# A change to a kernel

A Trainium2 kernel in raw Bass. Each change is traced through the code before it is run; then its result is given, and at the end why.

## The inputs

From the reference program:

~~~python
D_MODEL = 1024
BATCH = 1
SEQ = 512
DEPTH = 1
DEC_BATCH = 8
DEC_SEQ = 1
PAST_LEN = 512
PAGE_SIZE = 128
D_MIX = D_MODEL
H_A = 6
DK_A = 64
DV_A = 64
CHUNK_A = 64
H_B = 6
DK_B = 32
DV_B = 64
H_C = 4
DH_C = 64
DILATED_PAIRS = ((128, 1), (512, 4), (2048, 16))
QB_C = 128
QB_B = 128
N_GROUPS = 4
EXPERTS_PER_GROUP = 4
N_EXPERTS = N_GROUPS * EXPERTS_PER_GROUP
TOP_K_IN_GROUP = 2
D_FF_E = 512
PLE_DIM = 256
RMS_EPS = 1e-6
MASK_VALUE = -1e30
COL_SIZES = (H_A * DK_A, H_A * DK_A, H_A * DV_A, H_A * DV_A,
             H_B * 2 * DK_B, H_B * 2 * DK_B, H_B * DV_B,
             H_C * DH_C, H_C * DH_C, H_C * DH_C,
             H_C * DH_C, H_C * DH_C, H_C * DH_C,
             H_C * DH_C, H_C * DH_C, H_C * DH_C)
N_IN = 2 * H_A * DK_A + 2 * H_A * DV_A + 2 * H_B * 2 * DK_B + H_B * DV_B + 3 * len(DILATED_PAIRS) * H_C * DH_C
kernel_name = 'hybrid_hgrn2_diffattn_dilated_hmoe_step'
~~~

The reference program's inputs, by name, type and shape:

~~~text
x_prompt: float32 [1, 512, 1024]
x_sample: float32 [8, 1, 1024]
state_hgrn: float32 [1, 8, 6, 64, 64]
cache_k_diff: float32 [1, 40, 128, 6, 2, 32]
cache_v_diff: float32 [1, 40, 128, 6, 64]
cache_win128: float32 [1, 8, 128, 2, 4, 64]
cache_win512: float32 [1, 8, 512, 2, 4, 64]
cache_win2048: float32 [1, 8, 512, 2, 4, 64]
page_table: int32 [8, 4]
p_prompt: float32 [1, 1, 512, 256]
p_sample: float32 [1, 8, 1, 256]
norm_mix: float32 [1, 1024]
w_in: float32 [1, 1024, 4992]
hgrn_lb_logits: float32 [1, 384]
hgrn_norm: float32 [1, 64]
diff_lambda: float32 [1, 4, 32]
diff_norm: float32 [1, 64]
w_out: float32 [1, 1024, 1024]
norm_ffn: float32 [1, 1024]
router_group_w: float32 [1, 1024, 4]
router_group_b: float32 [1, 4]
router_expert_w: float32 [1, 1024, 16]
router_expert_b: float32 [1, 16]
moe_w_gate: float32 [1, 16, 1024, 512]
moe_w_up: float32 [1, 16, 1024, 512]
moe_w_down: float32 [1, 16, 512, 1024]
norm_ple: float32 [1, 1024]
ple_w_gate: float32 [1, 1024, 1024]
ple_w_proj: float32 [1, 256, 1024]
norm_final: float32 [1024]
~~~

## The kernel

This version passes the check below. Parts that the changes do not touch are left out, as marked.

~~~python
import numpy as np
import concourse.bass as bass
from concourse import mybir
from contextlib import ExitStack
F32 = mybir.dt.float32
BF16 = mybir.dt.bfloat16
I32 = mybir.dt.int32
U8 = mybir.dt.uint8
ALU = mybir.AluOpType
ACT = mybir.ActivationFunctionType
AX = mybir.AxisListType
P = 128
D = 1024
DC = D // P
SEQ = 512
NT = SEQ // P
NS = 8
NTOK = SEQ + NS
N_IN = 4992
# ... lines 20 to 33 left out
NE = 16
# ... lines 35 to 38 left out
MAXT = 2 * NE + 1
JOBS = (3, 3, 3, 4, 3, 3, 3, 3, 3, 2, 2, 2, 2, 2, 2, 2)
# ... lines 41 to 43 left out
RANK_AT = (0, 1, 2, 9, 3, 10, 4, 11, 5, 12, 6, 13, 7, 14, 8, 15)
STEP_JOBS = [JOBS[r] for r in RANK_AT]
BASE = [32 * sum(JOBS[:r]) for r in range(NE + 1)]
# ... lines 47 to 89 left out
    last = {sl: max(u for u in range(len(units)) if units[u][1] == sl) for sl in range(NSLAB)}
# ... lines 91 to 99 left out
    last, summed = unit_marks(units)
# ... lines 101 to 236 left out
def hybrid_kernel(nc, a, o):
    ctx = ExitStack()
    with ctx:
# ... lines 240 to 246 left out
        EXPERT = sb("EXPERT", [P, 2 * CAPW])
# ... lines 248 to 264 left out
        S = EXPERT[:, at0:at0 + SLAB].rearrange("p (c n) -> p c n", c=3)
# ... lines 266 to 279 left out
        dF_ = sb("dF", [P, 6 * SEQ])
        dF = dF_[:].rearrange("p (a c t) -> p a c t", a=2, c=3)
# ... lines 282 to 285 left out
        PT = sb("PT", [P, 2, SEQ])
# ... lines 287 to 295 left out
        gruns = sb("gruns", [P, DC])
        npage = sb("npage", [1, NS * PAGES], I32)
# ... lines 298 to 300 left out
        ps = ctx.enter_context(nc.psum_tensor("ps", [P, 8, 512], F32))
# ... lines 302 to 339 left out
        prodC = [dF_[0:96, b * 256:(b + 1) * 256] for b in range(6)]
        prodC += [EXPERT[0:96, 5 * D + k * 256:5 * D + (k + 1) * 256] for k in range(2)]
        prodD = xT[:].rearrange("p c t -> p (c t)")[:, DC * NTOK - NS * SLAB:].rearrange("p (b n) -> p b n", b=NS)
        ds = EXPERT[:, 2 * DC * SLAB + 12 * SEQ:2 * DC * SLAB + 12 * SEQ + NT * SLAB]
        hms = ds[0:96, 0:12]
        mB = ds[0:96, 16:24]
        hsel = ds[0:32, 32:36]
        mC = ds[0:32, 40:48]
        LD = ds[0:96, 48:56]
        LC = ds[0:32, 64:88].rearrange("p (g b) -> p g b", g=NG)
        st96 = ds[0:96, 96:104]
        st32 = ds[0:32, 112:120]
        anew = ds[0:8, 128:152]
        snd = ds[0:8, 160:172]
        snc = ds[0:8, 176:188].rearrange("p (g h) -> p g h", g=NG)
        MD = ds[0:8, 192:288]
        MC = ds[0:8, 288:384].rearrange("p (g b h) -> p g b h", g=NG, b=NS)
        dcst = ds[0:8, 768:768 + SLAB]
        names = """act_seq dve_seq pool_seq cload nload consts rstd_ok xn_ok xt_pe xt_ok gain_pe gain_ok unit_pe unit_ok outs
# ... lines 359 to 364 left out
            c_ok rank_pe rank_ok list_pe list_ok idxld past tab_rdy xg_idx mx_pe mx_ok sil_ok h_ok ht_pe ht_ok
            yc_ok comb_ok hn_e hn_ok hnt_pe hnt_ok  pg_pe pg_sig po_ok n4_e y_ok pleload  iot pp_t pp_c pp_m pp_o pload
            """.split()
        S_ = {n: sem(n) for n in names}
# ... lines 369 to 373 left out
        xgload = [sem(f"xgload{k}") for k in range(2)]
# ... lines 375 to 389 left out
        dflat = dF_[:]
        wflat = wk[:].rearrange("p a n -> p (a n)")
        xg = [PT[:].rearrange("p a n -> p (a n)"), dflat[:, D:2 * D]]
        xgT = [t_.rearrange("p (c t) -> p c t", c=DC) for t_ in (wflat[:, 2 * D:3 * D], samp_[:, N_IN - D:N_IN])]
# ... lines 394 to 396 left out
        Ub = [wflat[:, k * D:(k + 1) * D] for k in range(3)]
        Urow = [Ub[0], Ub[1], samp_[:, N_IN - D:N_IN], Ub[2], dflat[:, 10 * P:10 * P + D]]
        RT = [aflat[:, k * D:(k + 1) * D].rearrange("p (c t) -> p c t", c=DC) for k in range(4)]
        u2d = dram("u2d", [NTOK, D])
        q_d = dram("q_d", [NS, NQ])
        v_d = dram("v_d", [NS, SLAB])
        Yd = dram("Yd", [BASE[NE] + NE * 64, D])
        off = [0]
        def take(*shape, dt=F32):
            k = int(np.prod(shape))
            v_ = samp_[:, off[0]:off[0] + k]
            off[0] += k
            if dt != F32:
                v_ = v_.bitcast(dt)
            if len(shape) == 2:
                v_ = v_.rearrange("p (a b) -> p a b", a=shape[0])
            return v_
        T5 = NT + 1
        SEQ_T = (0, 1, NT, 2, 3)
        L = take(T5, 20)
        iti = take(P, dt=I32)
        iotaf = take(P)
        erow, jrow, xrow = iotaf[:, 0:NE], iotaf[:, 0:4], iotaf[:, 0:NE + 1]
        tokf, valid = take(T5), take(T5)
        toki = take(T5, dt=I32)
# ... lines 422 to 427 stand in the diff
        krev, key, rnk, capn, over = (take(NE) for _ in range(5))
        beats = take(NE, NE)
        okm = take(T5, NE)
        G = take(T5 * 5, 16).rearrange("p s (e f) -> p s e f", e=4)
        rs, cs = take(T5 * 5, 4), take(T5 * 5, 4)
        eq = [take(T5 * 5, 4) for _ in range(2)]
        ogv = take(T5, 4)
        O12, t12 = take(2 * T5, NE), take(2 * T5, NE)
        C = take(T5 * NE // 2, dt=BF16).rearrange("p (i e) -> p i e", i=T5)
        gm, gs, gw, e2, w1, w2 = (take(T5) for _ in range(6))
        t4 = take(T5, 4)
        m12, ek, rk, xk, qk, tk, mk = (take(2 * T5) for _ in range(7))
        q8 = take(2 * T5, 8)
        n8 = take(NE, 8)
        nx, incl, exc = (take(NE) for _ in range(3))
        hot = take(T5 * MAXT, dt=BF16).rearrange("p (m j) -> p m j", m=2 * T5)
        Tsel = take(2 * T5 * MAXT, dt=BF16).rearrange("p (m a j) -> p m a j", m=2 * T5, a=2)
        xcmp = take(NE + 1, NE)
        tabf = take(MAXT)
        tabi = take(MAXT, dt=I32)
        npf = take(2)
        npi = take(2, dt=I32)
# ... lines 450 to 455 stand in the diff
        z0 = 2 * BLOCK
        plp_ = EXPERT[:, z0:z0 + PC * D].rearrange("p (c n) -> p c n", c=PC)
        z0 += PC * D
        prow = [EXPERT[:, z0 + k * PLE:z0 + (k + 1) * PLE] for k in range(T5)]
        z0 += T5 * PLE
        pTt = [EXPERT[:, z0 + k * PLE:z0 + (k + 1) * PLE].rearrange("p (c t) -> p c t", c=PC) for k in range(2)]
        assert z0 + 2 * PLE <= 3 * BLOCK
        q0 = 3 * BLOCK
        nfin = EXPERT[:, q0:q0 + D]
        q0 += D
        hnT = [EXPERT[:, q0 + k * D:q0 + (k + 1) * D].rearrange("p (c t) -> p c t", c=DC) for k in range(2)]
        q0 += 2 * D
        sig = [EXPERT[:, q0 + k * D:q0 + (k + 1) * D] for k in range(2)]
        q0 += 2 * D
        pproj = [EXPERT[:, q0 + k * D:q0 + (k + 1) * D] for k in range(T5)]
        assert q0 + T5 * D <= 6 * BLOCK
        xflat = xT[:].rearrange("p c t -> p (c t)")
        assert off[0] <= N_IN - D
        PTf = PT[:].rearrange("p a n -> p (a n)")
        ybuf = [[aflat[:, k * D:(k + 1) * D] for k in range(2)], [aflat[:, (2 + k) * D:(3 + k) * D] for k in range(2)]]
        UNITS = projection_units()
        NU = len(UNITS)
        LASTU, SUMU = unit_marks(UNITS)
        STEPS = schedule(UNITS)
        QSL = SLAB // 4
# ... lines 481 to 504 left out
        assert all(j == 2 for j in STEP_JOBS[3::2])
        def phases(upto):
            return sum(1 + (j > 2) for j in STEP_JOBS[:upto])
        def phases_in(b, upto):
            return sum(1 + (STEP_JOBS[t] > 2) for t in range(b, upto, 2))
        PHASES = [(t, half) for t in range(STATIC) for half in range(1 + (STEP_JOBS[t] > 2))]
# ... lines 511 to 517 left out
        def width(p):
            step, half = PHASES[p]
            return 256 if half and STEP_JOBS[step] == 3 else 512
        PH1 = phases_in(1, STATIC)
        def stores(step):
            return {2: 2, 3: 6, 4: 4}[STEP_JOBS[step]]
# ... lines 524 to 527 left out
        def f2(ap, n):
            return ap.unsqueeze(2).to_broadcast([ap.shape[0], ap.shape[1], n])
        def f3(ap, n):
            return ap.unsqueeze(3).to_broadcast([ap.shape[0], ap.shape[1], ap.shape[2], n])
# ... lines 532 to 534 left out
        def _(sp):
# ... lines 536 to 584 left out
            def cached(b, kv):
# ... lines 586 to 595 left out
                for j in range(PAGES):
                    page = sp.value_load(npage[0:1, b * PAGES + j:b * PAGES + j + 1], min_val=0, max_val=NPOOL - 1)
                    sp.dma_start(kpage[buf][:, j, :].unsqueeze(1),
                                 pool_[bass.ds(page, 1)].rearrange("o t n -> t o n")).then_inc(ld, 16)
# ... lines 600 to 641 left out
            def load(step, kind, e):
                sp.dma_start(SLOT[slot(step, kind)].rearrange("p (e s n) -> p e s n", e=1, s=(1, 1, 2)[kind]),
                             wsrc[kind][:, e:e + 1] if isinstance(e, int) else wsrc[kind][:, bass.ds(e, 1)]
# ... lines 645 to 655 left out
            for p, i in enumerate(SEQ_T):
                sp.wait_ge(S_["u_ok"], p + 1)
                sp.dma_start(u2d[i * P:i * P + tile_rows(i), :], Urow[p][0:tile_rows(i), :]).then_inc(S_["u_st"], 16)
# ... lines 659 to 674 left out
            with sp.Fori(0, nloop) as i:
                e = sp.value_load(tabi[0:1, bass.ds(i + STATIC, 1)], min_val=0, max_val=NE - 1)
# ... lines 677 to 699 left out
        def _(pool):
            n = [0]
            def seq(ins):
                n[0] += 1
                ins.then_inc(S_["pool_seq"], 1)
                pool.wait_ge(S_["pool_seq"], n[0])
# ... lines 706 to 714 left out
            dist = iT[:, 0, 0:P].bitcast(I32)
            rowi = iT[:, 0, P:2 * P].bitcast(I32)
            coli = iT[:, 0, 2 * P:3 * P].bitcast(I32)
# ... lines 718 to 728 left out
            pool.wait_ge(S_["consts"], 5)
            pool.wait_ge(S_["tab_ok"], 1)
            own = mres[:].rearrange("p (a n) -> p a n", a=2)
            g.affine_select(out=own, in_=own, compare_op=ALU.is_ge, fill=NEG, base=0,
                            pattern=[[0, 2], [-1, P]], channel_multiplier=1).then_inc(S_["consts"], 1)
            pool.dma_start(Yd[BASE[NE]:].rearrange("(j p) n -> p j n", p=P),
                           PT[:].rearrange("p a n -> p (a n)").unsqueeze(1).to_broadcast([P, NE // 2, D])
                           ).then_inc(S_["idxld"], 16)
            for b in range(NS):
                kp, kd, q = kpage[b % 2], kdil[b % 2], qrep[b % 2]
                pool.wait_ge(kvload[b % 2], 16 * (KPER + 1) * (b // 2 + 1))
                g.tensor_tensor(kp, kp, q[:, 0:SLAB].unsqueeze(1).to_broadcast([P, PAGES, SLAB]), ALU.mult)
                g.tensor_tensor(kd[:, 0:2], kd[:, 0:2], q[:, SLAB:SLAB + 512].rearrange("p (g n) -> p g n", g=2), ALU.mult)
                g.tensor_tensor(kd[0:32, 2], kd[0:32, 2], q[0:32, SLAB + 512:NQ], ALU.mult).then_inc(S_["bq_ok"], 1)
            pool.wait_ge(S_["bq_ok"], NS)
            g.memset(ADz, 0.0)
            g.memset(ACz, 0.0).then_inc(S_["bq_ok"], 1)
            pool.wait_ge(S_["dec_done"], 1)
            seq(g.iota(toki, pattern=[[P, T5]], base=0, channel_multiplier=1))
            seq(g.memset(tri, 1.0))
            seq(g.memset(onesb, 1.0))
            seq(g.affine_select(out=tri, in_=tri, compare_op=ALU.is_ge, fill=0.0, base=-1,
                                pattern=[[1, P]], channel_multiplier=-1))
            seq(g.iota(iti, pattern=[[1, P]], base=0, channel_multiplier=0))
            g.memset(L, 0.0).then_inc(S_["iot"], 1)
# ... lines 754 to 775 stand in the diff
            pool.sem_inc(S_["past"], 1)
            for i in range(T5):
                r = tile_rows(i)
                if i >= 2:
                    pool.wait_ge(S_["comb_ok"], i - 1)
                for k in range(2):
                    g.indirect_dma_start(out=ybuf[i % 2][k][0:r, :], out_offset=None, in_=Yd,
                                         in_offset=bass.IndirectOffsetOnAxis(ap=seli[0:r, k * T5 + i:k * T5 + i + 1], axis=0)
                                         ).then_inc(yload[i % 2], 16)
        @block.scalar
        def _(act):
            n = [0]
            s = nc.scalar
            def seq(ins):
                n[0] += 1
                ins.then_inc(S_["act_seq"], 1)
                act.wait_ge(S_["act_seq"], n[0])
            act.dma_start(work2[0:24, 0:P], a["norms"]).then_inc(S_["nload"], 16)
            act.dma_start(work2[24:27, 0:P],
                          a["hgrn_lb_logits"].rearrange("l (c p) -> (l c) p", p=P)).then_inc(S_["nload"], 16)
            s.preload_act_table_set("natural_log_exp_and_others")
            act.wait_ge(S_["row_in"], 1)
            for i in range(NT + 1):
                r = tile_rows(i)
                act.wait_ge(xload[i], 16)
                seq(s.activation(work[0:r, 0:D], XM[0:r, i, :], ACT.Square, accum_out=ssq[0:r, i:i + 1]))
                seq(s.activation(ssq[0:r, i:i + 1], ssq[0:r, i:i + 1], ACT.Ln, bias=epsc[0:r, :], scale=1.0 / D))
                s.activation(rstd[0:r, i:i + 1], ssq[0:r, i:i + 1], ACT.Exp, scale=-0.5).then_inc(S_["rstd_ok"], 1)
            act.dma_start(gruns[:], a["norms"][8:16].rearrange("a (b c) -> (a b) c", c=DC)).then_inc(S_["cload"], 16)
# ... lines 805 to 1049 left out
            def store(p):
                step, half = PHASES[p]
                b, jobs, r = step % 2, STEP_JOBS[step], RANK_AT[step]
# ... lines 1053 to 1072 left out
            with act.Fori(0, nloop) as i:
# ... lines 1074 to 1078 left out
                for hf in range(2):
                    act.dma_start(yrow[bass.ds(i + STATIC, 1)][:, :, hf * 512:(hf + 1) * 512].rearrange("o p n -> p o n"),
                                  yb_[1][64 * hf:64 * hf + 64, 0:512].unsqueeze(1)).then_inc(ystore[1], 16)
# ... lines 1082 to 1119 left out
        def _(dve):
            n = [0]
            v = nc.vector
            def seq(ins):
                n[0] += 1
                ins.then_inc(S_["dve_seq"], 1)
                dve.wait_ge(S_["dve_seq"], n[0])
            v.memset(epsc, EPS).then_inc(S_["row_in"], 1)
            for i in range(NT + 1):
# ... lines 1129 to 1137 left out
                for h in range(2):
                    v.tensor_tensor(xT[:, 4 * h:4 * h + 4, i * P:i * P + r],
                                    ps[:, 2 * (i % 2) + h, :].rearrange("p (c t) -> p c t", c=4)[:, :, 0:r],
                                    f2(gains[:, 4 * h:4 * h + 4], r), ALU.mult).then_inc(S_["xt_ok"], 1)
# ... lines 1142 to 1149 left out
            seq(v.tensor_tensor(rw[:], rw[:], f2(gains[:, 8:16], 20), ALU.mult))
# ... lines 1151 to 1168 left out
            dist = iT[:, 0, 0:P].bitcast(I32)
            rowi = iT[:, 0, P:2 * P].bitcast(I32)
            coli = iT[:, 0, 2 * P:3 * P].bitcast(I32)
            md = iT[:, 1, 0:P].bitcast(I32)
            xr = iT[:, 1, P:2 * P].bitcast(I32)
# ... lines 1174 to 1187 left out
            def act_fn():
# ... lines 1189 to 1191 left out
                v.tensor_tensor(kF, kF, f2(omlb, NTOK), ALU.mult).then_inc(S_["prep_ok"], 1)
# ... lines 1193 to 1211 left out
            def gate_mul():
                dve.wait_ge(S_["row_exp"], 4)
                gt = gT.rearrange("p i n -> p (i n)").rearrange("p (h v) -> p h v", v=64)
                seq(v.tensor_tensor(gt, gt, hg[:].unsqueeze(1).to_broadcast([P, 30, 64]), ALU.mult))
            def lev_d(j):
# ... lines 1217 to 1221 left out
                if N == 1:
                    v.tensor_tensor(out[:, :, 0], b4[:, :, 0], f2(b4[:, :, 0, B - 1], 2 * B),
# ... lines 1224 to 1244 left out
            def lev_cp(i, l):
# ... lines 1246 to 1249 left out
                for e in range(2):
                    att = work2[:, e * SLAB:(e + 1) * SLAB].rearrange("p (c t) -> p c t", c=3)
                    src = ps[:, 2 + 2 * (k % 2) + e, 0:SLAB].rearrange("p (c t) -> p c t", c=3)
                    if l == 0:
                        last = v.tensor_tensor(att, src, ident[:].unsqueeze(1).to_broadcast([P, 3, P]), ALU.mult)
                    else:
                        last = v.copy_predicated(att, lmask[:, l - 1].unsqueeze(1).to_broadcast([P, 3, P]), src)
                last.then_inc(S_["lev_cp"], 1)
                dve.wait_ge(S_["lev_cp"], k + 1)
            def io_a(i):
# ... lines 1260 to 1262 left out
                v.tensor_tensor(work2[:, 1152:1536].rearrange("p (c t) -> p c t", c=3), b,
                                f2(b[:, :, P - 1], P), ALU.subtract).then_inc(S_["io_d"], 1)
# ... lines 1265 to 1271 left out
            def h_state(i):
                dve.wait_ge(S_["h_st_pe"], i + 1)
                src = ps[:, 7, 0:SLAB].rearrange("p (c n) -> p c n", c=3)
                bm = blk[:].unsqueeze(1).to_broadcast([P, 3, P])
                if i:
                    dve.wait_ge(S_["h_out_pe"], i + 1)
                    seq(v.tensor_tensor(Sadd, src, bm, ALU.mult))
                    seq(v.tensor_tensor(S, S, f2(ebl, P), ALU.mult))
# ... lines 1280 to 1313 left out
            def c_pv(n):
# ... lines 1315 to 1332 left out
                seq(v.tensor_tensor(both, both, tot.unsqueeze(1).to_broadcast([P, 2, HC]), ALU.mult))
                out = XM[:, x, 2 * SLAB:D]
                seq(v.tensor_tensor(out.rearrange("p (h d) -> p h d", h=HC), out.rearrange("p (h d) -> p h d", h=HC),
                                    f2(g_[:, HC:2 * HC], 64), ALU.mult))
# ... lines 1337 to 1344 left out
            def dec_new():
# ... lines 1346 to 1359 left out
                seq(v.tensor_tensor(MD.rearrange("p (b r) -> p b r", b=NS), snd.unsqueeze(1).to_broadcast([NS, NS, 12]),
                                    f2(ident[0:NS, 0:NS], 12), ALU.mult))
                for g in range(NG):
                    last = v.tensor_tensor(MC[:, g], snc[:, g].unsqueeze(1).to_broadcast([NS, NS, HC]),
                                           f2(ident[0:NS, 0:NS], HC), ALU.mult)
# ... lines 1365 to 1403 left out
            def dec_v(u):
                b, win = divmod(u, 2)
                dve.wait_ge(S_["pv_pe"], u + 1)
                if win:
                    v.tensor_tensor(prodC[b].rearrange("p (h d) -> p h d", h=HC),
                                    ps[0:96, 1, 0:256].rearrange("p (h d) -> p h d", h=HC),
                                    f2(sel4[0:96, 0:HC], 64), ALU.mult).then_inc(S_["pv_ok"], 1)
                else:
                    v.tensor_tensor(prodD[:, b].rearrange("p (h d) -> p h d", h=HB),
                                    ps[:, 0, 0:SLAB].rearrange("p (h d) -> p h d", h=HB),
                                    f2(sel4[:, 0:HB], 64), ALU.mult).then_inc(S_["pv_ok"], 1)
            def dst_new():
# ... lines 1416 to 1418 left out
                seq(v.tensor_tensor(stK, stK, kF[:, :, SEQ:NTOK].rearrange("p c b -> p b c").unsqueeze(3).to_broadcast(
# ... lines 1420 to 1422 left out
                for c in range(3):
                    seq(v.tensor_tensor(stS[:, :, c], stS[:, :, c], f2(fex[:, c], 64), ALU.mult))
                seq(v.tensor_tensor(Qz, id8.rearrange("p (b e) -> p b e", b=NS).unsqueeze(1).to_broadcast([P, 3, NS, NS]),
                                    qF[:, :, SEQ:NTOK].unsqueeze(3).to_broadcast([P, 3, NS, NS]), ALU.mult))
# ... lines 1427 to 1433 left out
            def dec_out():
                dve.wait_ge(S_["ot_pe"], 2)
                md = dcst[:, 0:SLAB].rearrange("p (h d) -> p h d", h=HB)
                seq(v.tensor_tensor(md, samp[:, 6 * SLAB:7 * SLAB].rearrange("p (h d) -> p h d", h=HB),
                                    f2(anew[:, 0:6], 64), ALU.mult))
# ... lines 1439 to 1441 left out
                for g in range(NG):
                    seq(v.tensor_tensor(dcst[:, 0:256].rearrange("p (h d) -> p h d", h=HC),
                                        samp3[:, g, 2].rearrange("p (h d) -> p h d", h=HC),
                                        f2(anew[:, 8 + 4 * g:12 + 4 * g], 64), ALU.mult))
# ... lines 1446 to 1450 left out
            def ro(i):
# ... lines 1452 to 1460 left out
                X3 = X.rearrange("p (h v) -> p h v", h=12)
                seq(v.tensor_tensor(sq, X, X, ALU.mult))
                v.tensor_reduce(q, sq.rearrange("p (h v) -> p h v", h=12), AX.X, ALU.add).then_inc(S_["ro_sq"], 1)
                dve.wait_ge(S_["ro_e"], i + 1)
                seq(v.tensor_tensor(X3, X3, f2(q, 64), ALU.mult))
                v.tensor_tensor(X[:, 0:SLAB], X[:, 0:SLAB], gT[:, i], ALU.mult)
                v.tensor_tensor(X3[:, 6:12], X3[:, 6:12], dg[:].unsqueeze(1).to_broadcast([P, 6, 64]),
                                ALU.mult).then_inc(S_["ro_ok"], 1)
            def finish(i):
                r = tile_rows(i)
                b = i % 2
                dve.wait_ge(S_["pg_sig"], i + 1)
                if i == 0:
                    dve.wait_ge(S_["pp_o"], T5)
                seq(v.tensor_tensor(sig[b][0:r], sig[b][0:r], pproj[i][0:r], ALU.mult))
                v.tensor_tensor(XM[0:r, i, :], XM[0:r, i, :], sig[b][0:r], ALU.add).then_inc(S_["po_ok"], 1)
            def last_norm(i):
                r = tile_rows(i)
                dve.wait_ge(S_["n4_e"], i + 1)
                dve.wait_ge(S_["pleload"], 32)
                v.scalar_tensor_tensor(out=XM[0:r, i, :], in0=XM[0:r, i, :], scalar=rstd[0:r, i:i + 1],
                                       in1=nfin[0:r, :], op0=ALU.mult, op1=ALU.mult).then_inc(S_["y_ok"], 1)
            does = dict(act_fn=act_fn, log_f=log_f, gate_fn=gate_fn, lev_d=lev_d, lev_q=lev_q, lev_cp=lev_cp, io_a=io_a, io_b=io_b, h_state=h_state,
                        d_s=d_s, d_t=d_t, c_s=c_s, c_pv=c_pv, dec_new=dec_new, dec_q=dec_q, dec_soft=dec_soft, dec_norm=dec_norm, gate_mul=gate_mul,
                        dec_wt=dec_wt, dec_v=dec_v, dst_new=dst_new, dst_o=dst_o, dec_out=dec_out, ro=ro)
# ... lines 1486 to 1491 stand in the diff
            seq(v.tensor_scalar(valid, tokf, float(NTOK), None, ALU.is_lt))
            seq(v.tensor_tensor(tokf, tokf, valid, ALU.mult))
            seq(v.tensor_copy(iti[:, 0:T5], tokf))
            seq(v.tensor_scalar(iti[:, T5:2 * T5], iti[:, 0:T5], P - 1, None, ALU.bitwise_and))
            seq(v.tensor_tensor(iti[:, 0:T5], iti[:, 0:T5], iti[:, T5:2 * T5], ALU.subtract))
            for k in range(2):
                v.tensor_copy(parts[:, k * T5:(k + 1) * T5, 0], iti[:, T5:2 * T5])
                seq(v.tensor_copy(parts[:, k * T5:(k + 1) * T5, 1], iti[:, 0:T5]))
# ... lines 1500 to 1505 stand in the diff
            def residual(p, h):
                i = SEQ_T[p]
                r = tile_rows(i)
                bk = 2 + 2 * (p % 2)
                dve.wait_ge(xload[i], 32)
                dve.wait_ge(S_["wo_pe"], WO_AT[i, h or 0])
                if h is None:
                    for q in range(4):
                        own = slice(q * 256, (q + 1) * 256)
                        last = v.tensor_tensor(XM[0:NS, i, own], XM[0:NS, i, own], ps[32 * q:32 * q + NS, bk, 0:256], ALU.add)
                    last.then_inc(S_["hres_ok"], 1)
                    return
                both = slice(h * 512, (h + 1) * 512)
                src = ps[0:r, bk + h, :]
                ins = v.tensor_tensor(XM[0:r, i, both], XM[0:r, i, both], src, ALU.add)
                if h != 0:
                    ins.then_inc(S_["hres_ok"], 1)
            def half_columns(p):
                r = tile_rows(SEQ_T[p])
                dve.wait_ge(S_["ut_pe"], p + 1)
                if p >= 4:
                    dve.wait_ge(S_["rl_pe"], p - 3)
                v.tensor_copy(RT[p % 4][:, 0:4, 0:r],
                              ps[:, 6, :].rearrange("p (c t) -> p c t", c=4)[:, :, 0:r]).then_inc(S_["ut_ok"], 1)
            def unit_rows(p):
# ... lines 1531 to 1573 left out
            S25 = T5 * 5
            seq(v.tensor_tensor(G, Lv.unsqueeze(2).to_broadcast([P, S25, 4, 4]),
                                Lv.unsqueeze(3).to_broadcast([P, S25, 4, 4]), ALU.is_ge))
            seq(v.tensor_tensor(G, G, before.unsqueeze(1).to_broadcast([P, S25, 4, 4]), ALU.mult))
            v.tensor_reduce(rs, G, AX.X, ALU.add)
            seq(v.tensor_reduce(cs, G.rearrange("p s e f -> p s f e"), AX.X, ALU.add))
            seq(v.tensor_tensor(rs, rs, cs, ALU.subtract))
            for k in range(2):
                last = v.tensor_tensor(eq[k], rs, place[k].unsqueeze(1).to_broadcast([P, S25, 4]), ALU.is_equal)
            seq(last)
            eqv = [e_.rearrange("p (i s) e -> p i s e", i=T5) for e_ in eq]
            seq(v.tensor_tensor(ogv, eqv[0][:, :, 0], f2(valid, 4), ALU.mult))
            for k in range(2):
                last = v.tensor_tensor(O12[:, k * T5:(k + 1) * T5].rearrange("p i (g e) -> p i g e", g=NGRP), eqv[k][:, :, 1:5],
                                       ogv.unsqueeze(3).to_broadcast([P, T5, 4, 4]), ALU.mult)
            seq(last)
            v.tensor_tensor(C, O12[:, 0:T5], O12[:, T5:2 * T5], ALU.add).then_inc(S_["c_ok"], 1)
            gl = L[:, :, 0:4]
            k5 = [P, 2, T5, NE]
            twice = t12.rearrange("p (k i) e -> p k i e", k=2)
            O4 = O12.rearrange("p (k i) e -> p k i e", k=2)
            def pick(out, values):
                seq(v.tensor_tensor(twice, O4, values, ALU.mult))
                seq(v.tensor_reduce(out, t12, AX.X, ALU.add))
            seq(v.tensor_reduce(gm, gl, AX.X, ALU.max))
            v.tensor_tensor(t4, gl, f2(gm, 4), ALU.subtract).then_inc(S_["rt_e"], 1)
# ... lines 1600 to 1607 stand in the diff
            seq(v.tensor_scalar(over, rnk, 8.5, None, ALU.is_lt))
            seq(v.scalar_tensor_tensor(out=capn, in0=rnk, scalar=float(FIXED), in1=over, op0=ALU.is_equal, op1=ALU.add))
# ... lines 1610 to 1615 stand in the diff
            seq(v.tensor_tensor(exc, incl, nx, ALU.subtract))
            seq(v.scalar_tensor_tensor(out=exc, in0=exc, scalar=float(NE - 1), in1=rnk, op0=ALU.add, op1=ALU.subtract))
            pick(rk, okm.unsqueeze(1).to_broadcast(k5))
            seq(v.tensor_tensor(q8, f2(rk, 8), kcon.unsqueeze(1).to_broadcast([P, 2 * T5, 8]), ALU.is_ge))
            seq(v.tensor_reduce(qk, q8, AX.X, ALU.add))
            pick(ek, rnk.unsqueeze(1).unsqueeze(1).to_broadcast(k5))
            v.tensor_scalar(mk, ek, float(FIXED), 32.0, ALU.is_equal, ALU.mult)
            pick(xk, exc.unsqueeze(1).unsqueeze(1).to_broadcast(k5))
            seq(v.tensor_scalar(mk, mk, 96.0, None, ALU.add))
            seq(v.scalar_tensor_tensor(out=rk, in0=qk, scalar=-64.0, in1=rk, op0=ALU.mult, op1=ALU.add))
            seq(v.scalar_tensor_tensor(out=mk, in0=rk, scalar=0.0, in1=mk, op0=ALU.is_lt, op1=ALU.mult))
            seq(v.tensor_tensor(rk, rk, mk, ALU.add))
            seq(v.tensor_scalar(mk, qk, 1.0, None, ALU.min))
            seq(v.tensor_tensor(xk, xk, qk, ALU.add))
            seq(v.tensor_tensor(xk, xk, mk, ALU.mult))
            seq(v.tensor_tensor(tk, xk, ek, ALU.add))
            v.tensor_tensor(Rsel, iotaf.unsqueeze(1).to_broadcast([P, 2 * T5, P]), f2(rk, P), ALU.is_equal)
# ... lines 1633 to 1638 stand in the diff
            seq(v.tensor_tensor(beats, rnk.unsqueeze(1).to_broadcast([P, NE, NE]), f2(erow, NE), ALU.is_equal))
            seq(v.tensor_tensor(beats, beats, erow.unsqueeze(1).to_broadcast([P, NE, NE]), ALU.mult))
# ... lines 1641 to 1648 stand in the diff
            seq(v.tensor_tensor(tk, tk, mk, ALU.min))
            seq(v.tensor_tensor(tk, tk, rk, ALU.add))
            seq(v.tensor_copy(seli, tk))
            v.tensor_copy(npi, npf).then_inc(S_["tab_rdy"], 1)
            dve.wait_ge(S_["gexp"], 2)
            seq(v.tensor_reduce(gs, t4, AX.X, ALU.add))
            seq(v.reciprocal(gw, gs))
            seq(v.tensor_scalar(gs, e2, 1.0, None, ALU.add))
            seq(v.reciprocal(w1, gs))
            seq(v.tensor_tensor(w1, w1, gw, ALU.mult))
# ... lines 1659 to 1668 stand in the diff
                v.tensor_tensor(h, h, ps[64:P, 2 + p % 2, 0:width(p)], ALU.mult).then_inc(S_["h_ok"], 1)
            def result(p):
                step, half = PHASES[p]
                b = step % 2
                dve.wait_ge(dn_pe[b], done(p))
                if p == 0:
                    dve.wait_ge(S_["u_st"], 16 * T5)
# ... lines 1676 to 1682 stand in the diff
                    nxt = PHASES[p][0] + 1
                    front(nxt + 1, nxt % 2, 32 * STEP_JOBS[nxt])
                if p:
                    result(p - 1)
            result(PH - 1)
            with dve.Fori(0, nloop) as i:
                dve.wait_ge(S_["sil_ok"], i + PH + 1)
                v.tensor_tensor(hid[0], hid[0], ps[64:P, 2, :], ALU.mult).then_inc(S_["h_ok"], 1)
                front(i + NE + 1, 1, 64)
                dve.wait_ge(dn_pe[1], i + PH1 + 1)
                dve.wait_ge(ystore[1], i * 32 + STORED[1])
                v.tensor_copy(yb_[1][:, 0:512], ps[:, 5, :]).then_inc(S_["yc_ok"], 1)
            def combine(i):
                r = tile_rows(i)
                dve.wait_ge(yload[i % 2], 32 * (i // 2 + 1))
                seq(v.scalar_tensor_tensor(out=XM[0:r, i, :], in0=ybuf[i % 2][0][0:r, :], scalar=w1[0:r, i:i + 1],
                                           in1=XM[0:r, i, :], op0=ALU.mult, op1=ALU.add))
                v.scalar_tensor_tensor(out=XM[0:r, i, :], in0=ybuf[i % 2][1][0:r, :], scalar=w2[0:r, i:i + 1],
                                       in1=XM[0:r, i, :], op0=ALU.mult, op1=ALU.add).then_inc(S_["comb_ok"], 1)
                dve.wait_ge(S_["hn_e"], i + 1)
                if i == 0:
                    dve.wait_ge(ystore[0], STORED[0])
                    dve.wait_ge(ystore[1], nloop * 32 + STORED[1])
                if i >= 3:
                    dve.wait_ge(S_["hnt_pe"], i - 2)
                v.tensor_scalar(Ub[i % 3][0:r, :], XM[0:r, i, :], rstd[0:r, i:i + 1], None,
                                ALU.mult).then_inc(S_["hn_ok"], 1)
            def gate_columns(i):
# ... lines 1711 to 1716 left out
                v.tensor_tensor(hnT[i % 2][:, :, 0:r], ps[:, 0:2, :].rearrange("p b (c t) -> p (b c) t", c=4)[:, :, 0:r],
                                f2(gains[:, 16:24], r), ALU.mult).then_inc(S_["hnt_ok"], 1)
# ... lines 1719 to 1731 left out
        def _(pe):
# ... lines 1733 to 1774 left out
            def lev_mm(i, l):
# ... lines 1776 to 1786 left out
                for c in range(3):
                    for e in range(2):
                        h = slice(64 * e, 64 * e + 64)
# ... lines 1790 to 1819 left out
            def d_s(n):
# ... lines 1821 to 1829 left out
                for m in range(2):
                    r = slice(64 * e + 32 * m, 64 * e + 32 * m + 32)
# ... lines 1832 to 1859 left out
            def c_s(n):
# ... lines 1861 to 1867 left out
                own = slice(x * P, (x + 1) * P)
                for g in ((1, 2) if kind == "res" else (0,)):
                    for e in range(2):
                        r = slice(64 * e, 64 * e + 64)
# ... lines 1872 to 1952 left out
            def dst_o():
# ... lines 1954 to 1956 left out
                for c in range(3):
                    for b in range(NS):
                        for e in range(2):
                            h = slice(64 * e, 64 * e + 64)
# ... lines 1961 to 2072 left out
            logits(2)
            wout(4, 0)
            columns_of(3)
            wout(4, 1)
            logits(3)
            wout(4, 2)
            columns_of(4)
            logits(4)
            def pcolumns(i):
                r = tile_rows(i)
                if i == 0:
                    pe.wait_ge(S_["pload"], 16 * (T5 + 1))
                if i >= 2:
                    pe.wait_ge(S_["pp_c"], i - 1)
                for c in range(PC):
                    last = t.transpose(ps[:, 2 + i % 2, c * P:c * P + r], prow[i][0:r, c * P:(c + 1) * P], ident[0:r, 0:r])
                last.then_inc(S_["pp_t"], 1)
            def pproducts(i):
                r = tile_rows(i)
                pe.wait_ge(S_["pp_c"], i + 1)
                if i >= 2:
                    pe.wait_ge(S_["pp_o"], i - 1)
                for hf in range(2):
                    for c in range(PC):
                        last = t.matmul(ps[0:r, 4 + 2 * (i % 2) + hf, :], pTt[i % 2][:, c, 0:r],
                                        plp_[:, c, hf * 512:(hf + 1) * 512], start=(c == 0), stop=(c == PC - 1))
# ... lines 2099 to 2115 stand in the diff
                    pe.wait_ge(xgload[b], n_ld)
                for c in range(DC):
                    last = t.transpose(ps[:, c // 4, (c % 4) * P:(c % 4) * P + r], xg[b][0:r].rearrange("t (p c) -> t c p", c=DC)[:, c],
                                       ident[0:r, 0:r])
                last.then_inc(S_["mx_pe"], 1)
            def gate_up(step, half, bank, c0, c1):
                x = xgT[step % 2]
                for c in range(c0, c1):
                    for q in range(4):
                        w = weight(step, q // 2)[:, c, :]
                        if half and STEP_JOBS[step] == 3:
                            last = t.matmul(ps[32 * q:32 * q + 32, bank, 0:256], x[:, c, 64:96],
                                            w[:, 256 * (q % 2):256 * (q % 2) + 256], start=(c == 0), stop=(c == DC - 1))
                        else:
                            at = 64 * half + 32 * (q % 2)
                            last = t.matmul(ps[32 * q:32 * q + 32, bank, :], x[:, c, at:at + 32], w,
                                            start=(c == 0), stop=(c == DC - 1))
                if c1 == DC:
                    last.then_inc(gu_pe[step % 2], 1)
            def gate_up_start(p):
                step, half = PHASES[p]
                if half == 0:
                    pe.wait_ge(S_["mx_ok"], step + 1)
                    for kind in range(2):
                        pe.wait_ge(wload[slot(step, kind)], 16 * uses(step, kind))
                gate_up(step, half, 2 + p % 2, 0, DC // 2)
# ... lines 2142 to 2146 left out
                for f in range(n):
                    last = t.transpose(ps[:, HT_BANK[k], 64 * f:64 * f + 64], h[:, f // 2, f % 2], ident[0:64, 0:64])
                last.then_inc(S_["ht_pe"], 1)
            def hidden(p):
                pe.wait_ge(S_["h_ok"], p + 1)
                columns_of_h(p % 2, width(p) // P)
            def down(step, half, k, f0, f1):
                for f in range(f0, f1):
                    for q in range(4):
                        w = weight(step, 2)[:, f]
                        if half and STEP_JOBS[step] == 3:
                            at = 64 * (f % 2) + 32 * (f // 2)
                            last = t.matmul(ps[32 * q:32 * q + 32, 5 + k, 0:256], hidT[k][:, at:at + 32],
                                            w[:, 256 * q:256 * q + 256], start=(f == 0), stop=(f == FC - 1))
                        else:
                            at, hf = 64 * f + 32 * (q % 2), q // 2
                            last = t.matmul(ps[32 * q:32 * q + 32, 5 + k, :], hidT[k][:, at:at + 32],
                                            w[:, hf * 512:(hf + 1) * 512], start=(f == 0), stop=(f == FC - 1))
                if f1 == FC:
                    last.then_inc(dn_pe[step % 2], 1)
            def down_start(p, f1):
                step, half = PHASES[p]
                pe.wait_ge(S_["ht_ok"], p + 1)
                if half == 0:
                    pe.wait_ge(wload[slot(step, 2)], 16 * uses(step, 2))
# ... lines 2172 to 2179 stand in the diff
                    hidden(p - 1)
                gate_up_rest(p)
                if ends_step(p):
                    nxt = PHASES[p][0] + 1
                    rows(nxt % 2, 32 * STEP_JOBS[nxt], 16 * (nxt // 2 + 1))
                if p:
                    down_start(p - 1, FC if p < PH - 1 else FC // 2)
            hidden(PH - 1)
            step, half = PHASES[PH - 2]
            down(step, half, 0, FC // 2, FC)
            down_start(PH - 1, FC)
            pe.wait_ge(S_["tab_rdy"], 1)
            nloop = pe.value_load(npi[0:1, 0:1], min_val=1, max_val=NE + 1)
            with pe.Fori(0, nloop) as i:
                pe.wait_ge(S_["mx_ok"], i + NE)
                for kind in range(2):
                    pe.wait_ge(wload[slot(STATIC, kind)], i * 16 + 16 * uses(STATIC, kind))
                gate_up(STATIC, 0, 2, 0, DC)
                pe.wait_ge(xgload[1], i * 16 + 16 * (LOOP_AT + 2))
                pe.sem_inc(S_["past"], 1)
                rows(1, 64, None)
                pe.wait_ge(S_["h_ok"], i + PH + 1)
                pe.sem_inc(S_["past"], 1)
                columns_of_h(0, FC)
                pe.wait_ge(S_["yc_ok"], i + PH)
                pe.wait_ge(S_["ht_ok"], i + PH + 1)
# ... lines 2206 to 2273 left out
~~~

## The check

Each version is built for the chip and then run in the instruction-level simulator with its race detector on. The run must end, and the outputs must be finite and agree with the reference within bounds. A version can fail by a data race, a semaphore race, a deadlock, NaN or inf, wrong values, a read of memory that it has not written, or a refusal by the build. The simulator fills memory that was never written with NaN and refuses most reads of bytes that still belong to an earlier tile.

## Change 1, to the kernel above

~~~diff
--- before.py
+++ after.py
@@ -422,6 +422,10 @@
         tri = take(P // 2, dt=BF16)
         onesb = take(P // 2, dt=BF16)
         parts = take(2 * T5, 2)
+        partsb = take(T5, dt=BF16).rearrange("p (i a) -> p i a", i=T5)
+        early = take(P)
+        pos0 = take(T5)
+        idx0 = take(1, dt=I32)
         before = take(4, 4)
         place = [take(4) for _ in range(2)]
         kcon = take(8)
@@ -450,6 +454,7 @@
         seli = take(2 * T5, dt=I32)
         idxall = take(MAXT, dt=I32)
         idxc = [take(1, dt=I32) for _ in range(2)]
+        R0 = dF_[:, 1280:1280 + T5 * P // 2].bitcast(BF16).rearrange("p (m n) -> p m n", m=T5)
         Rsel = dF_[:, 0:T5 * P].bitcast(BF16).rearrange("p (m n) -> p m n", m=2 * T5)
         assert off[0] <= N_IN, off[0]
         ple_ = EXPERT[:, 0:DC * D].rearrange("p (c n) -> p c n", c=DC)
@@ -754,22 +759,25 @@
             pool.wait_ge(S_["idxld"], 16)
             pool.wait_ge(S_["list_ok"], 1)
             pool.wait_ge(S_["u_st"], 16 * T5)
+            g.indirect_dma_start(out=xg[0][0:32 * STEP_JOBS[0]], out_offset=None, in_=u2d,
+                                 in_offset=bass.IndirectOffsetOnAxis(ap=idx0[0:32 * STEP_JOBS[0]], axis=0)).then_inc(xgload[0], 16)
+            pool.wait_ge(S_["list_ok"], 2)
             def gather(j, b, r, count):
                 g.tensor_copy(idxc[b], idxall[:, j]).then_inc(S_["xg_idx"], 1)
                 pool.wait_ge(S_["xg_idx"], count)
                 pool.sem_inc(S_["past"], 1)
                 g.indirect_dma_start(out=xg[b][0:r], out_offset=None, in_=u2d,
                                      in_offset=bass.IndirectOffsetOnAxis(ap=idxc[b][0:r], axis=0)).then_inc(xgload[b], 16)
-            for step in range(NE):
+            for step in range(1, NE):
                 if step >= 2:
                     pool.wait_ge(S_["mx_pe"], step - 1)
                 r = RANK_AT[step]
-                gather(slice(r, r + 1), step % 2, 32 * JOBS[r], step + 1)
+                gather(slice(r, r + 1), step % 2, 32 * JOBS[r], step)
             pool.wait_ge(S_["tab_rdy"], 1)
             nloop = pool.value_load(npi[0:1, 0:1], min_val=1, max_val=NE + 1)
             with pool.Fori(0, nloop) as i:
                 pool.wait_ge(S_["mx_pe"], i + NE)
-                gather(bass.ds(i + NE, 1), 1, 64, i + NE + 1)
+                gather(bass.ds(i + NE, 1), 1, 64, i + NE)
             pool.wait_ge(ystore[0], STORED[0])
             pool.wait_ge(ystore[1], nloop * 32 + STORED[1])
             pool.wait_ge(S_["mx_ok"], nloop + NE)
@@ -1486,6 +1494,10 @@
             for step, *arg in STEPS:
                 if step in does:
                     does[step](*arg)
+            def front(n, b, r):
+                dve.wait_ge(S_["mx_pe"], n)
+                v.tensor_tensor(xgT[b][:, :, 0:r], ps[:, 0:2, :].rearrange("p b (c t) -> p (b c) t", c=4)[:, :, 0:r],
+                                f2(gruns[:], r), ALU.mult).then_inc(S_["mx_ok"], 1)
             dve.wait_ge(S_["iot"], 1)
             seq(v.tensor_copy(iotaf, iti))
             seq(v.tensor_copy(tokf, toki))
@@ -1500,6 +1512,8 @@
             seq(v.tensor_tensor(before, jrow.unsqueeze(1).to_broadcast([P, 4, 4]), f2(jrow, 4), ALU.is_lt))
             seq(v.tensor_scalar(place[0], jrow, -3.0, None, ALU.add))
             seq(v.tensor_scalar(place[1], jrow, -2.0, None, ALU.add))
+            v.tensor_copy(partsb, parts[:, 0:T5])
+            seq(v.tensor_scalar(early, iotaf, -1024.0, None, ALU.add))
             seq(v.tensor_scalar(kcon, iotaf[:, 1:9], 64.0, None, ALU.mult))
             seq(v.tensor_scalar(krev, erow, -1e6, FIXED * 1e6, ALU.mult, ALU.add))
             seq(v.scalar_tensor_tensor(out=krev, in0=krev, scalar=0.0, in1=erow, op0=ALU.max, op1=ALU.subtract))
@@ -1600,8 +1614,10 @@
             pick(m12, L[:, :, 4:20].unsqueeze(1).to_broadcast(k5))
             v.tensor_tensor(e2, m12[:, T5:2 * T5], m12[:, 0:T5], ALU.subtract).then_inc(S_["rt_e"], 1)
             dve.wait_ge(S_["rank_pe"], 1)
-            cnt = ps[:, 1, 80:96]
-            ranks = ps[:, 1, 0:80].rearrange("p (i e) -> p i e", i=T5)
+            cnt = ps[:, 6, 80:96]
+            ranks = ps[:, 6, 0:80].rearrange("p (i e) -> p i e", i=T5)
+            seq(v.scalar_tensor_tensor(out=pos0, in0=C[:, :, 0], scalar=-1024.0, in1=ranks[:, :, 0], op0=ALU.mult, op1=ALU.add))
+            v.tensor_tensor(R0, early.unsqueeze(1).to_broadcast([P, T5, P]), f2(pos0, P), ALU.is_equal).then_inc(S_["rank_ok"], 1)
             seq(v.scalar_tensor_tensor(out=key, in0=cnt, scalar=float(NE), in1=krev, op0=ALU.mult, op1=ALU.add))
             seq(v.tensor_tensor(beats, key.unsqueeze(1).to_broadcast([P, NE, NE]), f2(key, NE), ALU.is_gt))
             seq(v.tensor_reduce(rnk, beats, AX.X, ALU.add))
@@ -1610,6 +1626,8 @@
             v.scalar_tensor_tensor(out=okm, in0=capn.unsqueeze(1).to_broadcast([P, T5, NE]), scalar=-32.0, in1=ranks,
                                    op0=ALU.mult, op1=ALU.add)
             seq(v.scalar_tensor_tensor(out=over, in0=capn, scalar=-32.0, in1=cnt, op0=ALU.mult, op1=ALU.add))
+            dve.wait_ge(S_["list_pe"], 1)
+            v.tensor_copy(idx0, ps[:, 2, 0:1]).then_inc(S_["list_ok"], 1)
             seq(v.tensor_tensor(n8, f2(over, 8), kcon.unsqueeze(1).to_broadcast([P, NE, 8]), ALU.is_gt))
             seq(v.tensor_reduce(nx, n8, AX.X, ALU.add))
             seq(v.tensor_tensor_scan(incl, ones[:, 0:NE], nx, 0.0, ALU.mult, ALU.add))
@@ -1633,6 +1651,9 @@
             seq(v.tensor_tensor(hot, iotaf[:, 0:MAXT].unsqueeze(1).to_broadcast([P, 2 * T5, MAXT]), f2(tk, MAXT), ALU.is_equal))
             v.tensor_tensor(Tsel, hot.unsqueeze(2).to_broadcast([P, 2 * T5, 2, MAXT]), f3(parts, MAXT),
                             ALU.mult).then_inc(S_["rank_ok"], 1)
+            front(1, 0, 32 * STEP_JOBS[0])
+            dve.wait_ge(S_["list_pe"], 2)
+            v.tensor_copy(idxall, ps[:, 6, 96:96 + MAXT]).then_inc(S_["list_ok"], 1)
             seq(v.tensor_tensor(xcmp, incl.unsqueeze(1).to_broadcast([P, NE + 1, NE]), f2(xrow, NE), ALU.is_le))
             seq(v.tensor_reduce(tabf[:, NE:MAXT], xcmp, AX.X, ALU.add))
             seq(v.tensor_scalar(tabf[:, NE:MAXT], tabf[:, NE:MAXT], float(NE - 1), None, ALU.min))
@@ -1641,8 +1662,6 @@
             seq(v.tensor_reduce(tabf[:, 0:NE], beats, AX.X, ALU.add))
             seq(v.tensor_copy(tabi, tabf))
             seq(v.tensor_scalar(npf, incl[:, NE - 1:NE].to_broadcast([P, 2]), 1.0, None, ALU.add))
-            dve.wait_ge(S_["list_pe"], 1)
-            v.tensor_copy(idxall, ps[:, 1, 96:96 + MAXT]).then_inc(S_["list_ok"], 1)
             seq(v.tensor_scalar(mk, tk, FIXED + 0.5, 32.0, ALU.is_gt, ALU.mult))
             seq(v.scalar_tensor_tensor(out=mk, in0=tk, scalar=96.0, in1=mk, op0=ALU.mult, op1=ALU.add))
             seq(v.tensor_scalar(tk, tk, 64.0, float(BASE[NE] - 64 * NE), ALU.mult, ALU.add))
@@ -1659,10 +1678,6 @@
             seq(v.tensor_tensor(w2, w1, e2, ALU.mult))
             dve.wait_ge(S_["tab_rdy"], 1)
             nloop = dve.value_load(npi[0:1, 0:1], min_val=1, max_val=NE + 1)
-            def front(n, b, r):
-                dve.wait_ge(S_["mx_pe"], n)
-                v.tensor_tensor(xgT[b][:, :, 0:r], ps[:, 0:2, :].rearrange("p b (c t) -> p (b c) t", c=4)[:, :, 0:r],
-                                f2(gruns[:], r), ALU.mult).then_inc(S_["mx_ok"], 1)
             def gated(p):
                 dve.wait_ge(S_["sil_ok"], p + 1)
                 h = hid[p % 2][:, 0:width(p)]
@@ -1676,7 +1691,6 @@
                 if half == 0 and step >= 2:
                     dve.wait_ge(ystore[b], stored_before(step))
                 v.tensor_copy(yb_[b][:, 512 * half:512 * half + width(p)], ps[:, 5 + p % 2, 0:width(p)]).then_inc(S_["yc_ok"], 1)
-            front(1, 0, 32 * STEP_JOBS[0])
             for p in range(PH):
                 gated(p)
                 if ends_step(p):
@@ -2099,17 +2113,16 @@
                 last.then_inc(S_["pp_m"], 1)
             pe.wait_ge(S_["c_ok"], T5 + 1)
             Cf = C.rearrange("p i e -> p (i e)")
-            t.matmul(ps[:, 1, 0:T5 * NE], tri, Cf, start=True, stop=False)
+            t.matmul(ps[:, 6, 0:T5 * NE], tri, Cf, start=True, stop=False)
             for k in range(1, T5):
-                t.matmul(ps[:, 1, k * NE:T5 * NE], onesb, Cf[:, 0:(T5 - k) * NE], start=False, stop=(k == T5 - 1))
+                t.matmul(ps[:, 6, k * NE:T5 * NE], onesb, Cf[:, 0:(T5 - k) * NE], start=False, stop=(k == T5 - 1))
             for k in range(T5):
-                last = t.matmul(ps[:, 1, T5 * NE:(T5 + 1) * NE], onesb, C[:, k], start=(k == 0), stop=(k == T5 - 1))
+                last = t.matmul(ps[:, 6, T5 * NE:(T5 + 1) * NE], onesb, C[:, k], start=(k == 0), stop=(k == T5 - 1))
             last.then_inc(S_["rank_pe"], 1)
             pe.wait_ge(S_["rank_ok"], 1)
-            for m in range(2 * T5):
+            for i in range(T5):
                 for k in range(2):
-                    last = t.matmul(ps[:, 1, 96:96 + MAXT], Rsel[:, m], Tsel[:, m, k], start=(m + k == 0),
-                                    stop=(m + k == 2 * T5))
+                    last = t.matmul(ps[:, 2, 0:1], R0[:, i], partsb[:, i, k:k + 1], start=(i + k == 0), stop=(i + k == T5))
             last.then_inc(S_["list_pe"], 1)
             def rows(b, r, n_ld):
                 if n_ld is not None:
@@ -2172,8 +2185,13 @@
                 if p >= 2:
                     pe.wait_ge(S_["yc_ok"], p - 1)
                 down(step, half, p % 2, 0, f1)
-            pe.wait_ge(S_["list_ok"], 1)
             rows(0, 32 * STEP_JOBS[0], 16)
+            pe.wait_ge(S_["rank_ok"], 2)
+            for m in range(2 * T5):
+                for k in range(2):
+                    last = t.matmul(ps[:, 6, 96:96 + MAXT], Rsel[:, m], Tsel[:, m, k], start=(m + k == 0),
+                                    stop=(m + k == 2 * T5))
+            last.then_inc(S_["list_pe"], 1)
             for p in range(PH):
                 gate_up_start(p)
                 if p:
~~~

### Trace

1. The diff, in order.
 - `samp_` takes: `partsb`, `early`, `pos0`, `idx0`.
 - View `R0` on `dF_[:, 1280:1600]`, bf16 [P, 5, 128].
 - Pool: a gather for step 0 through `idx0` after `list_ok` 1, then a wait for `list_ok` 2; `xg_idx` counts drop by one.
 - DVE: `front` is defined earlier; `partsb` and `early` are filled; `ranks`/`cnt` move from bank 1 to bank 6; `pos0` and `R0` are written with a `rank_ok` increment; `idx0` is copied from bank 2; `front(1, ...)` and the `idxall` copy move up.
 - PE: rank matmuls in bank 6; a short list in bank 2; `rows(0)` comes before the long list, which goes to bank 6.

2. Space in `samp_`. With T5=5 and MAXT=33 the old takes run 100+128+128+10+5+128+20+16+8+8=551, then 80+256+80+400+200+200+20+320+40+30+20+70+80+128+48=2523, then hot 165, Tsel 330, xcmp 272, tables 66, npf/npi 4, seli 10, idxall 33, idxc 2: 3405 words. The new takes add 5+128+5+1=139, giving 3544. The assert needs at most 4992-1024=3968. It fits, below `Urow[2]` and `xgT[1]`.

3. New operands. `partsb` is 5 words, so 10 bf16, [P,5,2], matching `parts[:, 0:T5]`. Its values are at most 127 and multiples of 128 up to 512, exact in bf16. `idx0` is written from PSUM into SBUF by DVE and read by a Pool DMA. `pos0` has one PSUM input, `ranks`, and one SBUF input, `C`. The Trainium skill's PSUM page allows VectorE one PSUM tensor input. All are legal, and each is written before its first read.

4. Could the semaphores lock? DVE: `rank_ok` 1 after `R0`; PE then runs ten matmuls and gives `list_pe` 1; DVE copies `idx0`, `list_ok` 1; Pool gathers into `xg[0]`, `xgload[0]`=16; PE `rows(0)` gives `mx_pe` 1. DVE gave `rank_ok` 2 before `front(1)`, so PE, after `rows(0)`, proceeds to the long list and `list_pe` 2; DVE copies `idxall`, `list_ok` 2; Pool goes on. No cycle. `xg_idx`: step 1 is increment 1, step 15 increment 15, loop i=0 increment 16 = `i + NE`. The counts agree.

5. PSUM banks. Does the bank 6 rank product meet the `half_columns` reads? The last copy from bank 6 precedes on DVE the instruction carrying `c_ok`, and PE waits `T5 + 1`. Bank 2: `residual(4)` reads it on DVE before that too. `gate_up_start(0)` rewrites bank 2 after `mx_ok` 1, behind the `idx0` copy. The long list starts bank 6 again only after `rank_ok` 2, behind the reads of `ranks` and `cnt`. The first `down` into bank 6 follows `h_ok` from DVE, after the `idxall` copy. The banks hold.

6. Buffers under `R0`. `dflat` is `dF_[:]`, so columns 1280 to 1599 also belong to `xg[1] = dflat[:, D:2 * D]`, 1024 to 2047, and to `Urow[4] = dflat[:, 10 * P:10 * P + D]`, 1280 to 2303. `Rsel` ends at 640, and so touched neither.
 - Does the step 1 gather into `xg[1]` meet the reads of `R0`? Pool waits `list_ok` 2, which follows `list_pe` 2, after the short list on PE. It is ordered.
 - Does the write of `R0` meet a reader of `Urow[4]`? SP runs `for p, i in enumerate(SEQ_T)`, and at p=4, i=3 waits `u_ok` 5 and starts `sp.dma_start(u2d[i * P:i * P + tile_rows(i), :], Urow[p][0:tile_rows(i), :]).then_inc(S_["u_st"], 16)`: 128 rows by 1024 columns, read by DMA from those very bytes.

7. What would order that DMA read before `R0`? `u_st` reaching 80 announces its end; the Trainium skill's DMA page says the full completion count is what tells that a transfer is done. The waits on `u_st` in print are Pool's `pool.wait_ge(S_["u_st"], 16 * T5)`, before the step 0 gather, and DVE's `dve.wait_ge(S_["u_st"], 16 * T5)` in `result(0)`. DVE reaches `R0` through `rank_pe`; PE reached that through `c_ok`, given by DVE. The Pool wait stands after `list_ok` 1, which itself comes after `R0`, so it cannot reach back. DVE's own wait is later still, past `gated(0)`. The PE transposes end before the logits, but say nothing of the DMA. Lines 1531 to 1573 are left out; the wait in `result(0)` would be needless if they held one. On the printed lines the write of `R0` and the store of the last unit rows are unordered, on overlapping bytes of all 128 partitions.

8. `front(1)` writes `xgT[0]`, which is `wflat[:, 2 * D:3 * D]`, also `Urow[3]`. Does it race with the store? `front` waits `mx_pe` 1, behind `xgload[0]`, behind Pool's `u_st` wait at 80. Ordered.

9. Are the rows of the early gather the right ones? `pos0 = -1024*C + ranks` matches `early = iotaf - 1024` at n = rank when C is 1; otherwise it is at least 0 and matches nothing. So row n holds the token of rank n, with `tri` strict and ranks from 0. `krev` favours expert 0 and gives it place 0.
 The output index instead uses `rk`. For place 0, `over`=1 and `capn`=1 (FIXED is 3 by `JOBS`, being the 4), so `okm` = rank-32. Rank 0: qk=0, rk=-32, negative, mk=96, rk=64. Rank 31: 95. Rank 32: 0. Rank 95: 63. `Rsel` used this `rk`, so the old list rotated by 32, as `seli` still does.
 Now row 0 holds rank 0 while the combine for rank 0 reads row 64, holding the token of rank 64 or an empty slot's token 0. Expert 0's outputs would go to the wrong tokens.

10. Weighing. The semaphore chain, banks and space hold. Two faults stand: `R0` written over `Urow[4]` while the store to `u2d` may still read it, with no wait between, and expert 0's rows not rotated as `seli` expects. The second is finite and shows only when outputs are compared; the first is met during the run, where the race detector watches. The forecast is a data race on `dF_` columns 1280 to 1599, with wrong values behind it should an unseen wait order the store.

Verdict before the run: it fails with a data race (chance of passing: 4 in 100).

### Result

The version failed with a data race.

~~~text
RaceCondition: Single-core race (core 0)
WRITE(dF) without proper synchronization with prior op READ(dF) that updates u_st to 80, but this WRITE only waited on u_st >= 0. The prior op is SDMA packets on HWDGE queue of SP (qSPDynamicHW) engines 0,1,2,3,4,5,6,7,8,9,10,11,12,13,14,15 (#219 on engine 0).
Prior Instruction I-1153 :  SP DMACopy wait:S[u_ok]>=5 out=[dt.float32@u2d_set+393216:[[1024, 128], [1, 1024]]] in=[dt.float32@dF_set+1280:[[3072, 128], [1, 1024]]] queue=qSPDynamicHW mode=Copy oob_is_err=True cce_op=AluOpType.bypass single_packet=False ant_dge_precooked=True  update:S[u_st]+=16
Current Instruction I-4095 : DVE TensorTensor wait:S[dve_seq]>=236 out=[dt.bfloat16@dF_set+2560:[[6144, 128], [1, 640]]] in=[dt.float32@samp_set+524:[[4992, 128], [0, 5], [1, 128]], dt.float32@samp_set+652:[[4992, 128], [1, 5], [0, 128]]] op=AluOpType.is_equal  update:S[rank_ok]++1
~~~

## Trying a fix

Steps 6 and 7 found it: the WRITE is the `R0` product at I-4095, the READ the `Urow[4]` store at I-1153 that brings `u_st` to 80. DVE must wait for that total before `R0`. Step 9's missing rotation needs `early` shifted: rows 0-63 take ranks 32-95, rows 64-95 ranks 0-31.

~~~diff
--- before.py
+++ after.py
@@ -1514,5 +1514,6 @@
             seq(v.tensor_scalar(place[1], jrow, -2.0, None, ALU.add))
             v.tensor_copy(partsb, parts[:, 0:T5])
-            seq(v.tensor_scalar(early, iotaf, -1024.0, None, ALU.add))
+            v.tensor_scalar(early[:, 0:64], iotaf[:, 0:64], -992.0, None, ALU.add)
+            seq(v.tensor_scalar(early[:, 64:P], iotaf[:, 64:P], -1088.0, None, ALU.add))
             seq(v.tensor_scalar(kcon, iotaf[:, 1:9], 64.0, None, ALU.mult))
             seq(v.tensor_scalar(krev, erow, -1e6, FIXED * 1e6, ALU.mult, ALU.add))
@@ -1618,4 +1619,5 @@
             ranks = ps[:, 6, 0:80].rearrange("p (i e) -> p i e", i=T5)
             seq(v.scalar_tensor_tensor(out=pos0, in0=C[:, :, 0], scalar=-1024.0, in1=ranks[:, :, 0], op0=ALU.mult, op1=ALU.add))
+            dve.wait_ge(S_["u_st"], 16 * T5)
             v.tensor_tensor(R0, early.unsqueeze(1).to_broadcast([P, T5, P]), f2(pos0, P), ALU.is_equal).then_inc(S_["rank_ok"], 1)
             seq(v.scalar_tensor_tensor(out=key, in0=cnt, scalar=float(NE), in1=krev, op0=ALU.mult, op1=ALU.add))
~~~

All five stores finish before `R0` is written. They depend on `u_ok`, not on `rank_ok`, so the wait adds no cycle. Rank 0 now matches column 64 and rank 32 column 0, as in `rk`; tokens outside expert 0 keep nonnegative `pos0` and match nothing. No space or count changes. The remaining risk is a left-out user of banks 2 or 6, or of the buffers that `front(1)` now reaches earlier. Chance of passing: 85 in 100.

The patched version passed the check.

The run confirms both hunks together, neither alone; the patched version was not run on a chip. The wait cures the race and keeps the early list. "DVE must wait for that total before `R0`" is too strong: `R0` on columns clear of the store would need no such wait. Given up is the overlap of `R0` and the DVE ranking behind it with the stores. The `u_st` wait in `result(0)` is now redundant.

## Why change 1 failed

The rule: a DMA's full completion count, and not a part of it, shows it is done, so an engine's write to its source bytes must be ordered after its end, as by a wait for that count, made by that engine or by one whose work is ordered before the write. It comes from the Trainium skill's DMA page. Before the change `Rsel` lay in columns 0 to 639, clear of the store, so these lines needed no wait.

A chip could be harmed: a late store would put mask bits into rows of `u2d` that the gathers fetch.

The trace in hindsight. Steps 6 and 7 decided it, and they hold. The message settles the doubt about the left-out lines 1531 to 1573, since DVE had waited for no `u_st` value.

Step 9's second fault was not reached by the failing run, so its wrong values were not observed. The patched version does not have it: `early` is n-992 for n below 64, so row n takes rank n+32, and n-1088 from 64 on, so rows 64 to 95 take rank n-64, agreeing with `rk`. Rows 96 to 127 are not gathered in step 0. Step 9 takes FIXED from `JOBS`, though its line is left out; place 0 needs only that it is not 0. Step 5 leaves out `pcolumns` and `pproducts`, whose calls are not printed and which use banks 2 and 6; the simulator pass shows no conflict there.

To carry over. When a scratch view is placed on a reused buffer, list every other view of those columns, DMA sources included, and find what orders each DMA's end before the first write, as the wait on the store's full count does here. When a list is built early by a new formula, check its row order against the index that later reads the results.
